# A change to a kernel

A Trainium2 kernel in Tile for eight cores. Each change is traced through the code before it is run; then its result is given, and at the end why.

## The inputs

From the reference program:

~~~python
D_MODEL = 2048
BATCH = 1
SEQ = 256
DEPTH = 2
HEAD_DIM = 128
N_ATTN_HEADS = D_MODEL // (2 * HEAD_DIM)
N_CONV_GROUPS = D_MODEL // (2 * HEAD_DIM)
D_ATTN = N_ATTN_HEADS * HEAD_DIM
D_CONV = N_CONV_GROUPS * HEAD_DIM
D_MIX = D_ATTN + D_CONV
D_IN = 3 * D_ATTN + 3 * D_CONV
SPLIT_POINTS = (D_ATTN, 2 * D_ATTN, 3 * D_ATTN, 3 * D_ATTN + D_CONV, 3 * D_ATTN + 2 * D_CONV)
D_FF = 4 * D_MODEL
CONV_WIDTH = 3
DILATED_CONFIGS = ((128, 1), (512, 4), (2048, 16))
BAND_BLOCK = 128
ROPE_THETA = 10000.0
DEEPNORM_ALPHA = (2 * DEPTH) ** 0.25
DEEPNORM_BETA = (8 * DEPTH) ** -0.25
MOD_SCALE = 0.1
LN_EPS = 1e-5
RMS_EPS = 1e-6
NEG_INF = -1e30
kernel_name = "hymba_dilated_attn_shortconv_deepnorm_adaln"
_drawn_inputs = setup_float32
def setup_float32(seed: int = 0) -> dict:
    key = jax.random.key(0)
    ks = jax.random.split(key, 16)
    f32 = jnp.float32
    col_scale = jnp.ones((D_IN,), f32).at[2 * D_ATTN:3 * D_ATTN].set(DEEPNORM_BETA)
    return {
        "x": jax.random.normal(ks[0], (BATCH, SEQ, D_MODEL), f32),
        "c": jax.random.normal(ks[1], (BATCH, D_MODEL), f32),
        "w_in": jax.random.normal(ks[2], (DEPTH, D_MODEL, D_IN), f32) * (D_MODEL ** -0.5) * col_scale,
        "conv_w": jax.random.normal(ks[3], (DEPTH, CONV_WIDTH, D_CONV), f32) * (CONV_WIDTH ** -0.5),
        "mix_norm_g": 1.0 + 0.02 * jax.random.normal(ks[4], (DEPTH, D_MIX), f32),
        "w_out": jax.random.normal(ks[5], (DEPTH, D_MIX, D_MODEL), f32) * (D_MIX ** -0.5) * DEEPNORM_BETA,
        "w_mod": jax.random.normal(ks[6], (DEPTH, D_MODEL, 6 * D_MODEL), f32) * (D_MODEL ** -0.5) * MOD_SCALE,
        "b_mod": 0.01 * jax.random.normal(ks[7], (DEPTH, 6 * D_MODEL), f32),
        "ln1_g": 1.0 + 0.02 * jax.random.normal(ks[8], (DEPTH, D_MODEL), f32),
        "ln1_b": 0.01 * jax.random.normal(ks[9], (DEPTH, D_MODEL), f32),
        "w_ff1": jax.random.normal(ks[10], (DEPTH, D_MODEL, D_FF), f32) * (D_MODEL ** -0.5) * DEEPNORM_BETA,
        "w_ff2": jax.random.normal(ks[11], (DEPTH, D_FF, D_MODEL), f32) * (D_FF ** -0.5) * DEEPNORM_BETA,
        "ln2_g": 1.0 + 0.02 * jax.random.normal(ks[12], (DEPTH, D_MODEL), f32),
        "ln2_b": 0.01 * jax.random.normal(ks[13], (DEPTH, D_MODEL), f32),
    }
def setup_float32(seed=0):
    import zlib
    import numpy as np
    out = dict(_drawn_inputs(seed))
    spreads = {}
    factors = {'mix_norm_g': 5.493, 'ln1_b': 3.199, 'ln2_b': 3.284}
    for name, (base, spread) in spreads.items():
        noise = np.random.default_rng([zlib.crc32(name.encode()), seed]).standard_normal(out[name].shape)
        drawn = base * np.exp(spread * noise) if base else spread * noise
        out[name] = __import__('jax').numpy.asarray(drawn.astype(out[name].dtype))
    for name, factor in factors.items():
        out[name] = (out[name] * factor).astype(out[name].dtype)
    return out
def setup_inputs():
    return {k: jnp.asarray(v).astype(jnp.bfloat16) for k, v in setup_float32(0).items()}
~~~

## The kernel

This version passes the check below. Parts that the changes do not touch are left out, as marked.

~~~python
import math
import numpy as np
import concourse.bass as bass
from concourse import mybir
BF = mybir.dt.bfloat16
F32 = mybir.dt.float32
ALU = mybir.AluOpType
ACTF = mybir.ActivationFunctionType
ALL8 = ("core_a", "core_b", "hbm")
GROUPS = [list(range(8))]
D = 2048
S = 256
T = 128
L = 2
HD = 128
ALPHA = float((2 * L) ** 0.25)
LN_EPS = 1e-5
RMS_EPS = 1e-6
SCALE = HD ** -0.5
NEG = -1e30
NSLOT = 12
MAXOUT = 4
PW = 2 * (T + 2) + 4
def input_shard_spec():
    return {
        "x": (None, None, ALL8),
        "w_in": (None, None, "core_a"),
        "mix_norm_g": (None, ALL8),
        "w_out": (None, None, ALL8),
        "ln1_g": (None, ALL8),
        "ln1_b": (None, ALL8),
        "w_ff1": (None, None, ALL8),
        "w_ff2": (None, ALL8, None),
    }
# ... lines 35 to 46 left out
    ident = np.eye(128)
# ... lines 48 to 58 left out
def kernel(tc, ins, outs):
# ... lines 60 to 67 left out
    ET = mybir.EngineType
# ... lines 69 to 78 left out
    ):
        st1 = const.tile([20, 256], BF, name="st1")
        st2 = const.tile([16, 256], BF, name="st2")
        tb = const.tile([128, 768], BF, name="tb")
        xt = const.tile([128, 2, 256], BF, name="xt")
        selt = const.tile([128, 4], F32, name="selt")
        gb = const.tile([128, D], BF, name="gb")
        tf = const.tile([128, 384], F32, name="tf")
# ... lines 87 to 100 left out
        ident = tb[:, 0:128]
# ... lines 102 to 105 left out
        am, cm, esc, ebi = (selt[:, i : i + 1] for i in range(4))
        ones = const.tile([128, 128], BF, name="ones")
        nc.vector.memset(ones[:], 1.0)
        zz = const.tile([128, 512], BF, name="zz")
        nc.vector.memset(zz[:], 0.0)
        def warm(n):
            pw = pst.tile([128, 512], F32, name="st")
            for _ in range(n):
                nc.tensor.matmul(pw[:], ones[:], zz[:], start=True, stop=True)
        sgn = const.tile([128, 2], BF, name="sgn")
        nc.vector.memset(sgn[:, 0:1], -1.0 / D)
        nc.vector.memset(sgn[:, 1:2], 1.0 / D)
        epst = const.tile([128, 1], F32, name="epst")
        nc.vector.memset(epst[:], LN_EPS)
        nc.gpsimd.memset(gb[:], 0.0)
        rcp = [const.tile([128, 128], BF, name="rcp%d" % h) for h in range(2)]
        abp = [const.tile([128, 2, 128], BF, name="abp%d" % i) for i in range(3)]
        for a in (*rcp, *abp):
            nc.vector.memset(a[:], 0.0)
        identf = const.tile([128, 128], F32, name="identf")
        nc.vector.tensor_copy(identf[:], ident)
        prm1 = const.tile([128, 2, 20], F32, name="prm1")
        prm2 = const.tile([128, 2, 16], F32, name="prm2")
        def params(stage, prm, n):
            pt0 = pst.tile([128, 2, n], BF, name="st")
            for t in range(2):
                nc.tensor.transpose(pt0[:, t, :], stage[:, t * 128 : (t + 1) * 128], ident[0:n, 0:n])
            nc.vector.tensor_copy(prm[:], pt0[:])
        params(st1, prm1, 20)
        ex = const.tile([128, 2, 8], F32, name="ex")
# ... lines 136 to 138 left out
        cond = const.tile([128, 8, 2], BF, name="cond")
# ... lines 140 to 142 left out
        def lnp(i, l):
            return prm2[:, :, 2 * i + l]
        ubuf, vbuf, mbuf, rbuf = {}, {}, {}, {}
        for h in range(2):
            ubuf[h] = comm.tile([128, 8, PW], BF, name="uall%d" % h)
            mbuf[h] = comm.tile([128, 8, 2 * T], BF, name="mall%d" % h)
            rbuf[h] = comm.tile([128, 8, 2 * T], BF, name="rall%d" % h)
            vbuf[h] = comm.tile([128, 8, PW], BF, name="vall%d" % h)
        abuf = comm.tile([128, 8, 4], BF, name="aball")
# ... lines 152 to 154 left out
        pace = [MAXOUT]
        def stream(dst, src, after=None):
            d = nc.sync.dma_start(out=dst, in_=src)
            if len(chain) >= pace[0]:
                tc.add_manual_dep(d.ins, chain[-pace[0]].ins.name, sync_dep, reason="pace")
            if after is not None:
                tc.add_manual_dep(d.ins, after.ins.name, sync_dep, reason="yield to an exchange")
            chain.append(d)
        def load(src, k, parts=4, after=None):
            w = wp.tile([128, 4096], BF, name="w")
            wv = w[:].rearrange("p (k c) -> p k c", k=k)
            for a in range(0, k, k // parts):
                stream(wv[:, a : a + k // parts], src[:, a : a + k // parts], after if a == 0 else None)
            return wv
        def load_mod(l, v, after=None):
            src = ins["w_mod"][l].rearrange("(k p) (v c) -> p k v c", p=128, v=6)
            return load(src[:, :, v, bass.ds(pid * 256, 256)], 16, after=after)
        def load_in(l, s):
            src = ins["w_in"][l].rearrange("(k p) (s c) -> p k s c", p=128, s=3)
            return load(src[:, :, s, bass.ds((pid % 4) * 256, 256)], 16)
        def load_out(l, after=None):
            return load(ins["w_out"][l].rearrange("(k p) c -> p k c", p=128), 16, after=after)
        def load_ff1(l, j):
            src = ins["w_ff1"][l].rearrange("(k p) c -> p k c", p=128)
            return load(src[:, :, j * 256 : (j + 1) * 256], 16)
        def load_ff2(l, j):
            src = ins["w_ff2"][l].rearrange("(k p) c -> p k c", p=128)
            return load(src[:, :, j * 512 : (j + 1) * 512], 8)
        modt = const.tile([128, L, 6, 2], F32, name="modt")
        def mod_vec(l, v, wv):
            pm = pst.tile([128, 2], F32, name="st")
            for t in range(2):
                for k in range(16):
                    nc.tensor.matmul(
                        pm[:, t : t + 1],
                        wv[:, k, t * 128 : (t + 1) * 128],
                        cond[:, k // 2, k % 2 : k % 2 + 1],
                        start=k == 0,
                        stop=k == 15,
                    )
            m = modt[:, l, v, :]
            b = prm1[:, :, 8 + l * 6 + v]
            if v in (1, 2, 4, 5):
                nc.vector.scalar_tensor_tensor(m, pm[:], 1.0, b, op0=ALU.add, op1=ALU.add)
            else:
                nc.vector.tensor_tensor(m, pm[:], b, op=ALU.add)
        fold = const.tile([128, L, 2, 4, 2], F32, name="fold")
        def fold_vec(l, which, sc, sh):
            g, b = lnp(2 * which, l), lnp(2 * which + 1, l)
            f = fold[:, l, which]
            nc.vector.tensor_tensor(f[:, 0, :], g, sc, op=ALU.mult)
            nc.vector.tensor_tensor(f[:, 1, :], b, sc, op=ALU.mult)
            nc.vector.tensor_tensor(f[:, 1, :], f[:, 1, :], sh, op=ALU.add)
            nc.vector.tensor_scalar(f[:, 2, :], g, ALPHA, None, op0=ALU.mult)
            nc.vector.tensor_scalar(f[:, 3, :], b, ALPHA, None, op0=ALU.mult)
        xres = [const.tile([128, 2, T], F32, name="xres%d" % h) for h in range(2)]
        kT = const.tile([128, 2, S], BF, name="kT")
        vT = const.tile([128, 2, 2, T], BF, name="vT")
        pc = const.tile([128, 2, 2 + S], BF, name="pc")
        nc.vector.memset(pc[:], 0.0)
        wd = const.tile([128, L, 3, 2, 128], BF, name="wd")
        hT = [const.tile([128, 8, T], BF, name="hT%d" % h) for h in range(2)]
        abr = const.tile([128, 4, 256], BF, name="abr")
        def conv_diag(l):
            for i in range(3):
                for g in range(2):
                    nc.scalar.activation(
                        wd[:, l, i, g], ident, ACTF.Identity,
                        scale=prm2[:, g, 10 + 3 * l + i : 11 + 3 * l + i],
                    )
        with tc.collective(replica_groups=GROUPS, shared_outs=shared, sems=20) as cc:
            sems = iter(cc.sems)
            def allgather(dst, src):
                r = next(sems)
                inc = cc.remote_dma_broadcast_einops(
                    dst[:].bitcast(F32), src[:].bitcast(F32), remote_sem=r, repeat="R p f -> S p R f"
                )
                cc.wait_inc(r, inc, acquire=[dst[:]])
            def alltoall(dst, src):
                r = next(sems)
                inc = cc.remote_dma_broadcast_einops(
                    dst[:], src[:], remote_sem=r, rearrange="R p S f -> S p R f"
                )
                cc.wait_inc(r, inc, acquire=[dst[:]])
            def moving(buf, k, n):
                o = (k % 2) * (T + 2)
                return buf[:, k // 2, o : o + n]
            def proj_mm(ps, w, buf, g, n, more):
                for k in range(16):
                    nc.tensor.matmul(
                        ps[:, g, 0:n],
                        w[:, k, g * 128 : (g + 1) * 128],
                        moving(buf, k, n),
                        start=k == 0 and (g == 0 or not more),
                        stop=k == 15 and not more,
                    )
            def ab_copy(ps, s):
                nc.vector.tensor_copy(abp[s % 3][:, :, 0:2], ps[:, :, T : T + 2])
            def ab_rows(s):
                pt = pst.tile([128, 2, 128], BF, name="st")
                for g in range(2):
                    nc.tensor.transpose(pt[:, g, :], abp[s % 3][:, g, :], ident)
                nc.scalar.activation(
                    abr[:, s, :], pt[:].rearrange("p g c -> p (g c)"), ACTF.Identity
                )
            def ab_mm(w, s):
                pa = pst.tile([128, 2, 2], F32, name="st")
                for g in range(2):
                    for k in range(16):
                        nc.tensor.matmul(
                            pa[:, g, :],
                            w[:, k, g * 128 : (g + 1) * 128],
                            abuf[:, k // 2, 2 * (k % 2) : 2 * (k % 2) + 2],
                            start=k == 0,
                            stop=k == 15,
                        )
                nc.vector.tensor_copy(abp[s][:, :, 0:2], pa[:])
            def rank2(ps, s, rows):
                for g in range(2):
                    nc.tensor.matmul(
                        ps[:, g, 0:T],
                        abr[:, s, g * 128 : (g + 1) * 128],
                        rows[:],
                        start=False,
                        stop=g == 1,
                    )
            def rank2_apart(ps, s, rows):
                pc2 = patt.tile([128, 2, T], F32, name="att")
                for g in range(2):
                    nc.tensor.matmul(
                        pc2[:, g], abr[:, s, g * 128 : (g + 1) * 128], rows[:], start=True, stop=True
                    )
                cr = work.tile([128, 2, T], F32, name="cr")
                nc.scalar.activation(cr[:], pc2[:], ACTF.Identity)
                t1 = work.tile([128, 2, T], F32, name="t1")
                nc.vector.tensor_tensor(t1[:], ps[:, :, 0:T], cr[:], op=ALU.add)
                return t1
            def ln_send(ps, gate, f, h, dst, extra=True):
                z = half.tile([128, 2, T], F32, name="z%d" % h)
                zb = half.tile([128, 2, T], BF, name="zb%d" % h)
                zq = half.tile([128, 2, T], BF, name="zq%d" % h)
                for t in range(2):
                    nc.vector.scalar_tensor_tensor(
                        z[:, t, :], ps[:, t, :], gate[:, t : t + 1], xres[h][:, t, :],
                        op0=ALU.mult, op1=ALU.add,
                    )
                    nc.scalar.activation(zq[:, t], z[:, t], ACTF.Square)
                nc.vector.tensor_copy(zb[:], z[:])
                return [None, z, zb, zq, f, extra]
            def ln_scale(st, h):
                _, z, _, _, f, extra = st
                us = half.tile([128, PW], BF, name="us%d" % h)
                uv = us[:, 0 : 2 * T + 4].rearrange("p (t c) -> p t c", t=2)
                for t in range(2):
                    nc.vector.tensor_scalar(
                        uv[:, t, 0:T], z[:, t, :], f[:, 0, t : t + 1], None, op0=ALU.mult
                    )
                if extra:
                    nc.vector.tensor_copy(uv[:, :, T:], f[:, 0:2, :].rearrange("p i t -> p t i"))
                else:
                    nc.vector.memset(uv[:, :, T:], 0.0)
                st[0] = us
            def ln_stats(st, dst):
                us, z, zb, zq, _, _ = st
                pz = pst.tile([128, 2], F32, name="st")
                for i, a in enumerate((zb, zq)):
                    for t in range(2):
                        nc.tensor.matmul(
                            pz[:, i : i + 1], a[:, t, :], sgn[:, i : i + 1], start=t == 0, stop=t == 1
                        )
                ready = nc.vector.tensor_copy(us[:, 2 * T + 4 :].bitcast(F32), pz[:])
                allgather(dst, us)
                return z, ready
            def ln_recv(dst, key):
                s2 = work.tile([128, 2], F32, name="s2")
# ... lines 330 to 335 left out
                var = work.tile([128, 2], F32, name="var")
# ... lines 337 to 344 left out
                cols = half.tile([128, 2], F32, name="cols" + key)
# ... lines 346 to 348 left out
            def ln_rows(rc, key):
                pt = pst.tile([128, T], BF, name="st")
                nc.tensor.transpose(pt[:], rc[:], ident)
                rows = half.tile([128, T], BF, name="rows" + key)
                nc.scalar.activation(rows[:], pt[:], ACTF.Identity)
                return rows
            def ln_bcast(cols, key):
                pb = pst.tile([128, 2, T], F32, name="st")
                for i in range(2):
                    nc.tensor.transpose(
                        pb[:, i, :], cols[:, i : i + 1].broadcast_to([128, 128]), identf[:]
                    )
                bc = half.tile([128, 2, T], F32, name="bc" + key)
                nc.scalar.activation(bc[:], pb[:], ACTF.Identity)
                return bc
            def new_xres(z, bc, f, h):
                rb = bc[:, 0].unsqueeze(1).broadcast_to([128, 2, T])
                nb = bc[:, 1].unsqueeze(1).broadcast_to([128, 2, T])
                nc.gpsimd.tensor_tensor(z[:], z[:], rb, op=ALU.mult)
                nc.gpsimd.tensor_tensor(z[:], z[:], nb, op=ALU.add)
                for t in range(2):
                    nc.gpsimd.tensor_scalar(
                        xres[h][:, t, :], z[:, t, :], f[:, 2, t : t + 1], f[:, 3, t : t + 1],
                        op0=ALU.mult, op1=ALU.add,
                    )
            def attention(l, h, xb):
                cs = cos[:, h * T : (h + 1) * T].unsqueeze(1).broadcast_to([128, 2, T])
                sn = sin[:, h * T : (h + 1) * T].unsqueeze(1).broadcast_to([128, 2, T])
                qr = half.tile([128, 2, T], BF, name="qr%d" % h)
                nb = h + 1
                nk = nb * T
                for s, dst in ((0, qr[:]), (1, kT[:, :, h * T : (h + 1) * T])):
                    t1 = work.tile([128, 2, T], BF, name="t1b")
                    nc.vector.tensor_tensor(t1[:], xb[:, s], cs, op=ALU.mult)
                    t2 = work.tile([128, 2, T], BF, name="t2b")
                    nc.vector.tensor_tensor(t2[:], xb[:, s], sn, op=ALU.mult)
                    yield
                    pr = patt.tile([128, 2, T], F32, name="att")
# ... lines 387 to 391 left out
                for g in range(2):
                    pss = patt.tile([128, nk], F32, name="att")
                    nc.tensor.matmul(pss[:], qr[:, g, :], kT[:, g, 0:nk], start=True, stop=True)
                    sm = work.tile([128, 256], F32, name="sm")
                    mx = work.tile([128, 2], F32, name="mx")
# ... lines 397 to 401 left out
                    p = work.tile([128, 256], BF, name="p")
                    nc.scalar.activation(
                        p[:, 0:nk], sm[:, 0:nk], ACTF.Exp, bias=mx[:, 1:2], scale=SCALE
                    )
                    sc.append(p)
                yield
                pv = patt.tile([128, 2, T], BF, name="att")
                for g in range(2):
                    nc.tensor.transpose(pv[:, g, :], xb[:, 2, g, :], ident)
                nc.vector.tensor_copy(vT[:, :, h, :], pv[:])
                o = 2 + h * T
                nc.vector.tensor_tensor(pc[:, :, o : o + T], xb[:, 1], xb[:, 2], op=ALU.mult)
                yield
                pt = half.tile([128, 2, 2, T], BF, name="pt%d" % h)
                for g in range(2):
                    ppt = patt.tile([128, 2, T], BF, name="att")
                    for b in range(nb):
                        nc.tensor.transpose(ppt[:, b, :], sc[g][:, b * T : (b + 1) * T], ident)
                    nc.vector.tensor_copy(pt[:, g, 0:nb], ppt[:, 0:nb])
                pcv = patt.tile([128, 2, T], F32, name="att")
                for g in range(2):
                    for i in range(3):
                        nc.tensor.matmul(
                            pcv[:, g, :], wd[:, l, i, g], pc[:, g, o - 2 + i : o - 2 + i + T],
                            start=i == 0, stop=i == 2,
                        )
                cv = half.tile([128, 2, T], F32, name="cv%d" % h)
                nc.vector.scalar_tensor_tensor(
                    cv[:], pcv[:], cm, xb[:, 0], op0=ALU.mult, op1=ALU.mult
                )
                yield
                po = [patt.tile([128, T], F32, name="att") for g in range(2)]
                pl = patt.tile([128, 2, T], F32, name="att")
                osel = half.tile([128, 2, T], F32, name="osel%d" % h)
                sq = half.tile([128, 2, T], BF, name="sq%d" % h)
                l2 = half.tile([128, 2, T], BF, name="l2%d" % h)
                for g in range(2):
                    for b in range(nb):
                        nc.tensor.matmul(
                            po[g][:], vT[:, g, b, :], pt[:, g, b, :], start=b == 0, stop=b == nb - 1
                        )
                for b in range(nb):
                    nc.tensor.matmul(pl[:], ones[:], pt[:, :, b, :], start=b == 0, stop=b == nb - 1)
                nc.scalar.activation(l2[:], pl[:], ACTF.Square, scale=esc, bias=ebi)
                for g in range(2):
                    nc.vector.scalar_tensor_tensor(
                        osel[:, g], po[g][:], am, cv[:, g], op0=ALU.mult, op1=ALU.add
                    )
                    nc.scalar.activation(sq[:, g], osel[:, g], ACTF.Square)
                yield
                rr = half.tile([128, 2, T], F32, name="rr%d" % h)
                ms = half.tile([128, 2 * T], BF, name="ms%d" % h)
                for g in range(2):
                    pms = patt.tile([128, T], F32, name="att")
                    nc.tensor.matmul(pms[:], ones[:], sq[:, g], start=True, stop=False)
                    nc.tensor.matmul(pms[:], ones[:], l2[:, g], start=False, stop=True)
                    nc.scalar.activation(rr[:, g], pms[:], ACTF.Ln, scale=1.0 / HD)
                    nc.scalar.activation(rr[:, g], rr[:, g], ACTF.Exp, scale=-0.5)
                    nc.vector.scalar_tensor_tensor(
                        ms[:, g * T : (g + 1) * T], osel[:, g], prm2[:, g, 8 + l : 9 + l], rr[:, g],
                        op0=ALU.mult, op1=ALU.mult,
                    )
                allgather(mbuf[h], ms)
                yield
            pend = {}
            w0, w1_ = load_mod(0, 0), load_mod(0, 1)
            ws = [load_in(0, 0)]
            stream(tb[:, 256:768], b_dram[:, 256:768])
            ws.append(load_in(0, 1))
            stream(tf[:], f_dram[:, :])
            ws.append(load_in(0, 2))
            px = []
            for h in range(2):
                p = patt.tile([128, 2, T], BF, name="att")
# ... lines 476 to 480 left out
            for h in range(2):
                us = half.tile([128, PW], BF, name="us%d" % h)
# ... lines 483 to 488 left out
            for h in range(2):
                us, uv = us0[h]
                for t in range(2):
                    nc.vector.tensor_scalar(
                        uv[:, t, 0:T], px[h][:, t, :],
                        modt[:, 0, 1, t : t + 1], modt[:, 0, 0, t : t + 1],
                        op0=ALU.mult, op1=ALU.add,
                    )
                allgather(ubuf[h], us)
            params(st2, prm2, 16)
            conv_diag(0)
            zin = {}
            bcs = {}
            holds = [None] * 4
            for l in range(L):
                last = l == L - 1
                wm = {v: load_mod(l, v, after=holds[i + 1]) for i, v in enumerate((2, 4, 3))}
                wo = load_out(l)
                pace[0] = 3 if last else MAXOUT
                xb = [half.tile([128, 3, 2, T], BF, name="xb%d" % h) for h in range(2)]
                att = [attention(l, h, xb[h]) for h in range(2)]
                pss = {}
                fin = fold[:, 0, 1]
                def sec_mm(h, s, g):
                    if g == 0:
                        pss[h, s] = pacc.tile([128, 2, T + 2], F32, name="acc")
                    proj_mm(pss[h, s], ws[s], ubuf[h], g, T, l > 0)
                def sec_out(h, s):
                    ps = pss[h, s]
                    if l == 0:
                        nc.scalar.activation(xb[h][:, s], ps[:, :, 0:T], ACTF.Identity)
                    else:
                        rb = bcs[h][:, 0].unsqueeze(1).broadcast_to([128, 2, T])
                        rank2(ps, s, pend[h][0])
                        nc.vector.tensor_tensor(xb[h][:, s], ps[:, :, 0:T], rb, op=ALU.mult)
                def sec(h, s):
                    sec_mm(h, s, 0)
                    sec_mm(h, s, 1)
                    sec_out(h, s)
                def A():
                    next(att[0])
                def B():
                    next(att[1])
                def recv(h):
                    pend[h] = ln_recv(ubuf[h], "u%d" % h)
                def rows(h):
                    pend[h] = (ln_rows(pend[h][0], "u%d" % h), pend[h][1])
                    bcs[h] = ln_bcast(pend[h][1], "u%d" % h)
                def recv(h):
                    pend[h] = ln_recv(ubuf[h], "u%d" % h)
                def rows(h):
                    pend[h] = (ln_rows(pend[h][0], "u%d" % h), pend[h][1])
                    bcs[h] = ln_bcast(pend[h][1], "u%d" % h)
                def M(v):
                    mod_vec(l, v, wm[v])
                def out_mm(h, ps, t):
                    for k in range(16):
                        nc.tensor.matmul(
                            ps[:, t, :],
                            wo[:, k, t * 128 : (t + 1) * 128],
                            mbuf[h][:, k // 2, (k % 2) * T : (k % 2 + 1) * T],
                            start=k == 0,
                            stop=k == 15,
                        )
                if l == 0:
                    sec(0, 0)
                    A()
                    sec(1, 0)
                    A()
                    B()
                    sec(0, 1)
                    A()
                    B()
                    sec_mm(1, 1, 0)
                    A()
                    sec_mm(1, 1, 1)
                    sec_out(1, 1)
                    sec_mm(0, 2, 0)
                    A()
                    B()
                    sec_mm(0, 2, 1)
                    sec_out(0, 2)
                    B()
                    sec_mm(1, 2, 0)
                    A()
                    A()
                    sec_mm(1, 2, 1)
                    A()
                    sec_out(1, 2)
                    B()
                    B()
                    A()
                    M(2)
                    B()
                    B()
                    M(4)
                    B()
                    M(3)
                    warm(5)
                else:
                    recv(0)
                    sec_mm(0, 0, 0)
                    rows(0)
                    sec_mm(0, 0, 1)
                    sec_out(0, 0)
                    A()
                    sec_mm(0, 1, 0)
                    A()
                    sec_mm(0, 1, 1)
                    sec_out(0, 1)
                    A()
                    sec_mm(0, 2, 0)
                    A()
                    sec_mm(0, 2, 1)
                    A()
                    sec_out(0, 2)
                    recv(1)
                    sec_mm(1, 0, 0)
                    A()
                    A()
                    rows(1)
                    sec_mm(1, 0, 1)
                    A()
                    sec_out(1, 0)
                    B()
                    sec_mm(1, 1, 0)
                    A()
                    B()
                    sec_mm(1, 1, 1)
                    sec_out(1, 1)
                    B()
                    new_xres(zin[0], bcs[0], fin, 0)
                    new_xres(zin[1], bcs[1], fin, 1)
                    sec_mm(1, 2, 0)
                    B()
                    sec_mm(1, 2, 1)
                    B()
                    sec_out(1, 2)
                    M(2)
                    B()
                    B()
                    M(4)
                    M(3)
                    B()
                w1 = [load_ff1(l, j) for j in range(4)]
                if last:
                    wm5 = load_mod(l, 5)
                w2 = [load_ff2(l, j) for j in range(3)]
                if not last:
                    wm0 = load_mod(l + 1, 0)
                w2.append(load_ff2(l, 3))
                if not last:
                    wm5 = load_mod(l, 5)
                    wm1 = load_mod(l + 1, 1)
                if not last:
                    wnext = [load_in(l + 1, s) for s in range(3)]
                po = [pacc.tile([128, 2, T], F32, name="acc") for h in range(2)]
                out_mm(0, po[0], 0)
                out_mm(0, po[0], 1)
                if l > 0:
                    B()
                f1 = fold[:, l, 0]
                zf = {}
                st = ln_send(po[0], modt[:, l, 2], f1, 0, vbuf[0])
                fold_vec(l, 0, modt[:, l, 4], modt[:, l, 3])
                ln_scale(st, 0)
                if l > 0:
                    zf[0], _ = ln_stats(st, vbuf[0])
                    warm(4)
                out_mm(1, po[1], 0)
                if l == 0:
                    zf[0], _ = ln_stats(st, vbuf[0])
                out_mm(1, po[1], 1)
                st = ln_send(po[1], modt[:, l, 2], f1, 1, vbuf[1])
                ln_scale(st, 1)
                zf[1], _ = ln_stats(st, vbuf[1])
                if l == 0:
                    nc.gpsimd.dma_start(out=gb[0:1, :], in_=ins["ln2_g"][L - 1 : L, :])
# ... lines 667 to 669 left out
                def f_mm(h, j, g):
                    if g == 0:
                        pf[h, j] = pacc.tile([128, 2, T + 2], F32, name="acc")
                    proj_mm(pf[h, j], w1[j], vbuf[h], g, T + 2 if h == 0 else T, h == 1)
                def f_out(h, j):
                    ps = pf[h, j]
# ... lines 676 to 680 left out
                    r = work.tile([128, 2, T], F32, name="r")
                    rb = bcf[h][:, 0].unsqueeze(1).broadcast_to([128, 2, T])
                    nc.vector.scalar_tensor_tensor(
                        r[:], src[:], 0.0, rb, op0=ALU.max, op1=ALU.mult
                    )
                    nc.scalar.activation(hT[h][:, 2 * j : 2 * j + 2, :], r[:], ACTF.Square)
                def f_recv(h):
                    rws[h] = ln_recv(vbuf[h], "v%d" % h)
                def f_rows(h):
                    rws[h] = (ln_rows(rws[h][0], "v%d" % h), rws[h][1])
                    bcf[h] = ln_bcast(rws[h][1], "v%d" % h)
                warm(4)
                f_recv(0)
                if l == 0:
                    order = [(0, 0), (0, 1), (1, 0), (1, 1), (0, 2), (1, 2), (0, 3), (1, 3)]
                else:
                    order = [(0, 0), (0, 1), (0, 2), (1, 0), (0, 3), (1, 1), (1, 2), (1, 3)]
                b_at = order.index((1, 0))
                for i, (h, j) in enumerate(order):
                    f_mm(h, j, 0)
                    if i == b_at:
                        f_recv(1)
                    if i > 0:
                        ph, pj = order[i - 1]
                        if ph == 0:
                            ab_rows(pj)
                    f_mm(h, j, 1)
                    if h == 0:
# ... lines 709 to 713 left out
                    if i > 0:
                        f_out(*order[i - 1])
                f_out(*order[-1])
                new_xres(zf[0], bcf[0], f1, 0)
                new_xres(zf[1], bcf[1], f1, 1)
                if not last:
                    conv_diag(l + 1)
                fs = [half.tile([128, 8, 2 * T], BF, name="fs%d" % h) for h in range(2)]
                def g_mm(h, j):
                    ps = pacc.tile([128, 4, T], F32, name="acc")
                    for i in range(4):
                        for k in range(8):
                            nc.tensor.matmul(
                                ps[:, i, :],
                                w2[j][:, k, i * 128 : (i + 1) * 128],
                                hT[h][:, k, :],
                                start=k == 0,
                                stop=k == 7,
                            )
                    cp = nc.scalar.activation(
                        fs[h][:, 2 * j : 2 * j + 2, :].rearrange("p s f -> p (s f)"),
                        ps[:].rearrange("p i f -> p (i f)"),
                        ACTF.Identity,
                    )
                    if j == 3:
                        holds[h] = cp
                f2 = fold[:, l, 1]
                def reduce_send(h):
                    ps = pacc.tile([128, 2, T], F32, name="acc")
                    for r in range(8):
                        nc.tensor.matmul(
                            ps[:].rearrange("p t f -> p (t f)"), ident, rbuf[h][:, r, :],
                            start=r == 0, stop=r == 7,
                        )
                    return ln_send(ps, modt[:, l, 5], f2, h, ubuf[h], extra=False)
                if last:
                    mod_vec(l, 5, wm5)
                    nc.vector.tensor_copy(f2[:, 0, :], lnp(2, l))
                def a_send(h):
                    st = reduce_send(h)
                    ln_scale(st, h)
                    return st
                def finish_mm(h):
                    pys = []
                    for c in range(4):
                        py = (pacc if c % 2 else patt).tile(
# ... lines 760 to 768 left out
                def finish(h):
                    rc, cols = ln_recv(ubuf[h], "u%d" % h)
                    yt = half.tile([128, 8, 2 * T], BF, name="fs%d" % h)
# ... lines 772 to 789 left out
                if last:
# ... lines 791 to 795 left out
                    st = a_send(0)
                    g_mm(1, 2)
                    ln_stats(st, ubuf[0])
                    g_mm(1, 3)
                    alltoall(rbuf[1], fs[1])
                    finish(0)
                    st = a_send(1)
                    ln_stats(st, ubuf[1])
                    warm(8)
                    finish(1)
                else:
                    for j in range(4):
                        g_mm(0, j)
                    alltoall(rbuf[0], fs[0])
                    mod_vec(l + 1, 0, wm0)
                    g_mm(1, 0)
                    mod_vec(l, 5, wm5)
                    mod_vec(l + 1, 1, wm1)
                    fold_vec(l, 1, modt[:, l + 1, 1], modt[:, l + 1, 0])
                    abc = half.tile([128, 4], BF, name="abc")
                    nc.vector.tensor_copy(
                        abc[:].rearrange("p (t i) -> p t i", t=2), f2[:, 0:2, :].rearrange("p i t -> p t i")
                    )
                    allgather(abuf, abc)
                    st = a_send(0)
                    g_mm(1, 1)
                    zin[0], holds[2] = ln_stats(st, ubuf[0])
                    g_mm(1, 2)
                    g_mm(1, 3)
                    alltoall(rbuf[1], fs[1])
                    for s in range(3):
                        ab_mm(wnext[s], s)
                    for s in range(3):
                        ab_rows(s)
                    st = a_send(1)
                    zin[1], holds[3] = ln_stats(st, ubuf[1])
                    ws = wnext
~~~

## The check

Each version is built for the chip and then run in the instruction-level simulator with its race detector on. The run must end, and the outputs must be finite and agree with the reference within bounds. A version can fail by a data race, a semaphore race, a deadlock, NaN or inf, wrong values, a read of memory that it has not written, or a refusal by the build. The simulator fills memory that was never written with NaN and refuses most reads of bytes that still belong to an earlier tile. Tile gives a tile its slot at its first write; tiles of one tag take their slots in the order in which the code first writes them, while other ready work may be reordered; a deadlock over slots is found when the kernel is built. The race detector takes semaphore waits and drains, with what follows from them, as order. Queue order serves between TensorE's matmuls and transposes, except in the row-tile case below; on another engine it does not order a compute instruction's write after an earlier compute instruction's read, whatever the distance. It also counts as data races, when nothing orders them, two engines on one PSUM bank and 32-partition quadrant, reads included; two matmuls from different row tiles of one tiling mode into one bank and quadrant; and two Pool instructions in which different Q7 cores both read or both write the same 16 partitions, the cores being counted from each operand's start partition. A wait on an engine's compute instruction covers its earlier compute instructions. Most reads of SBUF or PSUM bytes last written under another tensor's name are refused, padding included.

## Change 1, to the kernel above

~~~diff
--- before.py
+++ after.py
@@ -199,14 +199,16 @@
             else:
                 nc.vector.tensor_tensor(m, pm[:], b, op=ALU.add)
         fold = const.tile([128, L, 2, 4, 2], F32, name="fold")
-        def fold_vec(l, which, sc, sh):
+        def fold_a(l, which, sc):
             g, b = lnp(2 * which, l), lnp(2 * which + 1, l)
             f = fold[:, l, which]
             nc.vector.tensor_tensor(f[:, 0, :], g, sc, op=ALU.mult)
             nc.vector.tensor_tensor(f[:, 1, :], b, sc, op=ALU.mult)
-            nc.vector.tensor_tensor(f[:, 1, :], f[:, 1, :], sh, op=ALU.add)
             nc.vector.tensor_scalar(f[:, 2, :], g, ALPHA, None, op0=ALU.mult)
             nc.vector.tensor_scalar(f[:, 3, :], b, ALPHA, None, op0=ALU.mult)
+        def fold_b(l, which, sh):
+            f = fold[:, l, which]
+            nc.vector.tensor_tensor(f[:, 1, :], f[:, 1, :], sh, op=ALU.add)
         xres = [const.tile([128, 2, T], F32, name="xres%d" % h) for h in range(2)]
         kT = const.tile([128, 2, S], BF, name="kT")
         vT = const.tile([128, 2, 2, T], BF, name="vT")
@@ -239,15 +241,16 @@
             def moving(buf, k, n):
                 o = (k % 2) * (T + 2)
                 return buf[:, k // 2, o : o + n]
-            def proj_mm(ps, w, buf, g, n, more):
-                for k in range(16):
-                    nc.tensor.matmul(
-                        ps[:, g, 0:n],
-                        w[:, k, g * 128 : (g + 1) * 128],
-                        moving(buf, k, n),
-                        start=k == 0 and (g == 0 or not more),
-                        stop=k == 15 and not more,
-                    )
+            def proj_mm(ps, w, buf, part, n, more):
+                for k in range(8 * part, 8 * part + 8):
+                    for g in range(2):
+                        nc.tensor.matmul(
+                            ps[:, g, 0:n],
+                            w[:, k, g * 128 : (g + 1) * 128],
+                            moving(buf, k, n),
+                            start=k == 0 and g == 0,
+                            stop=k == 15 and g == 1 and not more,
+                        )
             def ab_copy(ps, s):
                 nc.vector.tensor_copy(abp[s % 3][:, :, 0:2], ps[:, :, T : T + 2])
             def ab_rows(s):
@@ -413,11 +416,11 @@
                 nc.vector.tensor_tensor(pc[:, :, o : o + T], xb[:, 1], xb[:, 2], op=ALU.mult)
                 yield
                 pt = half.tile([128, 2, 2, T], BF, name="pt%d" % h)
-                for g in range(2):
-                    ppt = patt.tile([128, 2, T], BF, name="att")
+                ppt = patt.tile([128, 2, nb, T], BF, name="att")
+                for g in range(2):
                     for b in range(nb):
-                        nc.tensor.transpose(ppt[:, b, :], sc[g][:, b * T : (b + 1) * T], ident)
-                    nc.vector.tensor_copy(pt[:, g, 0:nb], ppt[:, 0:nb])
+                        nc.tensor.transpose(ppt[:, g, b, :], sc[g][:, b * T : (b + 1) * T], ident)
+                nc.vector.tensor_copy(pt[:, :, 0:nb], ppt[:])
                 pcv = patt.tile([128, 2, T], F32, name="att")
                 for g in range(2):
                     for i in range(3):
@@ -430,33 +433,32 @@
                     cv[:], pcv[:], cm, xb[:, 0], op0=ALU.mult, op1=ALU.mult
                 )
                 yield
-                po = [patt.tile([128, T], F32, name="att") for g in range(2)]
+                po = patt.tile([128, 2, T], F32, name="att")
                 pl = patt.tile([128, 2, T], F32, name="att")
                 osel = half.tile([128, 2, T], F32, name="osel%d" % h)
                 sq = half.tile([128, 2, T], BF, name="sq%d" % h)
                 l2 = half.tile([128, 2, T], BF, name="l2%d" % h)
+                for b in range(nb):
+                    nc.tensor.matmul(pl[:], ones[:], pt[:, :, b, :], start=b == 0, stop=b == nb - 1)
                 for g in range(2):
                     for b in range(nb):
                         nc.tensor.matmul(
-                            po[g][:], vT[:, g, b, :], pt[:, g, b, :], start=b == 0, stop=b == nb - 1
-                        )
-                for b in range(nb):
-                    nc.tensor.matmul(pl[:], ones[:], pt[:, :, b, :], start=b == 0, stop=b == nb - 1)
+                            po[:, g], vT[:, g, b, :], pt[:, g, b, :], start=b == 0, stop=b == nb - 1
+                        )
                 nc.scalar.activation(l2[:], pl[:], ACTF.Square, scale=esc, bias=ebi)
-                for g in range(2):
-                    nc.vector.scalar_tensor_tensor(
-                        osel[:, g], po[g][:], am, cv[:, g], op0=ALU.mult, op1=ALU.add
-                    )
-                    nc.scalar.activation(sq[:, g], osel[:, g], ACTF.Square)
+                nc.vector.scalar_tensor_tensor(
+                    osel[:], po[:], am, cv[:], op0=ALU.mult, op1=ALU.add
+                )
+                nc.scalar.activation(sq[:], osel[:], ACTF.Square)
                 yield
                 rr = half.tile([128, 2, T], F32, name="rr%d" % h)
                 ms = half.tile([128, 2 * T], BF, name="ms%d" % h)
-                for g in range(2):
-                    pms = patt.tile([128, T], F32, name="att")
-                    nc.tensor.matmul(pms[:], ones[:], sq[:, g], start=True, stop=False)
-                    nc.tensor.matmul(pms[:], ones[:], l2[:, g], start=False, stop=True)
-                    nc.scalar.activation(rr[:, g], pms[:], ACTF.Ln, scale=1.0 / HD)
-                    nc.scalar.activation(rr[:, g], rr[:, g], ACTF.Exp, scale=-0.5)
+                pms = patt.tile([128, 2, T], F32, name="att")
+                nc.tensor.matmul(pms[:], ones[:], l2[:], start=True, stop=False)
+                nc.tensor.matmul(pms[:], ones[:], sq[:], start=False, stop=True)
+                nc.scalar.activation(rr[:], pms[:], ACTF.Ln, scale=1.0 / HD)
+                nc.scalar.activation(rr[:], rr[:], ACTF.Exp, scale=-0.5)
+                for g in range(2):
                     nc.vector.scalar_tensor_tensor(
                         ms[:, g * T : (g + 1) * T], osel[:, g], prm2[:, g, 8 + l : 9 + l], rr[:, g],
                         op0=ALU.mult, op1=ALU.mult,
@@ -499,12 +501,11 @@
             conv_diag(0)
             zin = {}
             bcs = {}
-            holds = [None] * 4
+            late = [None]
             for l in range(L):
                 last = l == L - 1
-                wm = {v: load_mod(l, v, after=holds[i + 1]) for i, v in enumerate((2, 4, 3))}
                 wo = load_out(l)
-                pace[0] = 3 if last else MAXOUT
+                wm = {v: load_mod(l, v) for v in (2, 4, 3)}
                 xb = [half.tile([128, 3, 2, T], BF, name="xb%d" % h) for h in range(2)]
                 att = [attention(l, h, xb[h]) for h in range(2)]
                 pss = {}
@@ -551,31 +552,37 @@
                             stop=k == 15,
                         )
                 if l == 0:
-                    sec(0, 0)
-                    A()
-                    sec(1, 0)
-                    A()
-                    B()
-                    sec(0, 1)
+                    sec_mm(0, 0, 0)
+                    sec_mm(0, 0, 1)
+                    sec_out(0, 0)
+                    A()
+                    sec_mm(1, 0, 0)
+                    sec_mm(1, 0, 1)
+                    A()
+                    sec_out(1, 0)
+                    B()
+                    sec_mm(0, 1, 0)
+                    sec_mm(0, 1, 1)
+                    sec_out(0, 1)
                     A()
                     B()
                     sec_mm(1, 1, 0)
                     A()
                     sec_mm(1, 1, 1)
                     sec_out(1, 1)
+                    A()
+                    B()
                     sec_mm(0, 2, 0)
-                    A()
-                    B()
                     sec_mm(0, 2, 1)
                     sec_out(0, 2)
                     B()
                     sec_mm(1, 2, 0)
                     A()
+                    B()
                     A()
                     sec_mm(1, 2, 1)
-                    A()
                     sec_out(1, 2)
-                    B()
+                    A()
                     B()
                     A()
                     M(2)
@@ -583,81 +590,82 @@
                     B()
                     M(4)
                     B()
-                    M(3)
-                    warm(5)
                 else:
                     recv(0)
                     sec_mm(0, 0, 0)
+                    sec_mm(0, 0, 1)
+                    ab_mm(ws[0], 0)
                     rows(0)
-                    sec_mm(0, 0, 1)
+                    ab_rows(0)
+                    late[0] = a_send(1)
                     sec_out(0, 0)
                     A()
+                    zin[1], _ = ln_stats(late[0], ubuf[1])
                     sec_mm(0, 1, 0)
                     A()
+                    ab_mm(ws[1], 1)
                     sec_mm(0, 1, 1)
+                    ab_rows(1)
                     sec_out(0, 1)
                     A()
-                    sec_mm(0, 2, 0)
-                    A()
-                    sec_mm(0, 2, 1)
-                    A()
-                    sec_out(0, 2)
                     recv(1)
                     sec_mm(1, 0, 0)
                     A()
+                    sec_mm(1, 0, 1)
                     A()
                     rows(1)
-                    sec_mm(1, 0, 1)
-                    A()
+                    sec_mm(0, 2, 0)
                     sec_out(1, 0)
                     B()
+                    ab_mm(ws[2], 2)
+                    sec_mm(0, 2, 1)
+                    ab_rows(2)
+                    sec_out(0, 2)
+                    B()
                     sec_mm(1, 1, 0)
                     A()
-                    B()
                     sec_mm(1, 1, 1)
+                    A()
                     sec_out(1, 1)
+                    B()
+                    sec_mm(1, 2, 0)
+                    A()
+                    B()
+                    sec_mm(1, 2, 1)
+                    A()
+                    sec_out(1, 2)
                     B()
                     new_xres(zin[0], bcs[0], fin, 0)
                     new_xres(zin[1], bcs[1], fin, 1)
-                    sec_mm(1, 2, 0)
-                    B()
-                    sec_mm(1, 2, 1)
-                    B()
-                    sec_out(1, 2)
+                    B()
+                    B()
                     M(2)
-                    B()
-                    B()
-                    M(4)
-                    M(3)
                     B()
                 w1 = [load_ff1(l, j) for j in range(4)]
                 if last:
                     wm5 = load_mod(l, 5)
-                w2 = [load_ff2(l, j) for j in range(3)]
-                if not last:
-                    wm0 = load_mod(l + 1, 0)
-                w2.append(load_ff2(l, 3))
+                w2 = [load_ff2(l, j) for j in range(4)]
                 if not last:
                     wm5 = load_mod(l, 5)
                     wm1 = load_mod(l + 1, 1)
+                    wm0 = load_mod(l + 1, 0)
                 if not last:
                     wnext = [load_in(l + 1, s) for s in range(3)]
                 po = [pacc.tile([128, 2, T], F32, name="acc") for h in range(2)]
                 out_mm(0, po[0], 0)
                 out_mm(0, po[0], 1)
-                if l > 0:
-                    B()
                 f1 = fold[:, l, 0]
                 zf = {}
                 st = ln_send(po[0], modt[:, l, 2], f1, 0, vbuf[0])
-                fold_vec(l, 0, modt[:, l, 4], modt[:, l, 3])
+                if l > 0:
+                    B()
+                    M(4)
+                fold_a(l, 0, modt[:, l, 4])
+                M(3)
+                fold_b(l, 0, modt[:, l, 3])
                 ln_scale(st, 0)
-                if l > 0:
-                    zf[0], _ = ln_stats(st, vbuf[0])
-                    warm(4)
+                zf[0], _ = ln_stats(st, vbuf[0])
                 out_mm(1, po[1], 0)
-                if l == 0:
-                    zf[0], _ = ln_stats(st, vbuf[0])
                 out_mm(1, po[1], 1)
                 st = ln_send(po[1], modt[:, l, 2], f1, 1, vbuf[1])
                 ln_scale(st, 1)
@@ -691,10 +699,7 @@
                     bcf[h] = ln_bcast(rws[h][1], "v%d" % h)
                 warm(4)
                 f_recv(0)
-                if l == 0:
-                    order = [(0, 0), (0, 1), (1, 0), (1, 1), (0, 2), (1, 2), (0, 3), (1, 3)]
-                else:
-                    order = [(0, 0), (0, 1), (0, 2), (1, 0), (0, 3), (1, 1), (1, 2), (1, 3)]
+                order = [(0, 0), (0, 1), (1, 0), (0, 2), (1, 1), (0, 3), (1, 2), (1, 3)]
                 b_at = order.index((1, 0))
                 for i, (h, j) in enumerate(order):
                     f_mm(h, j, 0)
@@ -721,22 +726,20 @@
                 fs = [half.tile([128, 8, 2 * T], BF, name="fs%d" % h) for h in range(2)]
                 def g_mm(h, j):
                     ps = pacc.tile([128, 4, T], F32, name="acc")
-                    for i in range(4):
-                        for k in range(8):
+                    for k in range(8):
+                        for i in range(4):
                             nc.tensor.matmul(
                                 ps[:, i, :],
                                 w2[j][:, k, i * 128 : (i + 1) * 128],
                                 hT[h][:, k, :],
-                                start=k == 0,
-                                stop=k == 7,
+                                start=k == 0 and i == 0,
+                                stop=k == 7 and i == 3,
                             )
-                    cp = nc.scalar.activation(
+                    nc.scalar.activation(
                         fs[h][:, 2 * j : 2 * j + 2, :].rearrange("p s f -> p (s f)"),
                         ps[:].rearrange("p i f -> p (i f)"),
                         ACTF.Identity,
                     )
-                    if j == 3:
-                        holds[h] = cp
                 f2 = fold[:, l, 1]
                 def reduce_send(h):
                     ps = pacc.tile([128, 2, T], F32, name="acc")
@@ -807,26 +810,22 @@
                     for j in range(4):
                         g_mm(0, j)
                     alltoall(rbuf[0], fs[0])
-                    mod_vec(l + 1, 0, wm0)
                     g_mm(1, 0)
                     mod_vec(l, 5, wm5)
+                    g_mm(1, 1)
+                    st = reduce_send(0)
+                    g_mm(1, 2)
                     mod_vec(l + 1, 1, wm1)
-                    fold_vec(l, 1, modt[:, l + 1, 1], modt[:, l + 1, 0])
+                    fold_a(l, 1, modt[:, l + 1, 1])
+                    ln_scale(st, 0)
+                    zin[0], _ = ln_stats(st, ubuf[0])
+                    g_mm(1, 3)
+                    alltoall(rbuf[1], fs[1])
+                    mod_vec(l + 1, 0, wm0)
+                    fold_b(l, 1, modt[:, l + 1, 0])
                     abc = half.tile([128, 4], BF, name="abc")
                     nc.vector.tensor_copy(
                         abc[:].rearrange("p (t i) -> p t i", t=2), f2[:, 0:2, :].rearrange("p i t -> p t i")
                     )
                     allgather(abuf, abc)
-                    st = a_send(0)
-                    g_mm(1, 1)
-                    zin[0], holds[2] = ln_stats(st, ubuf[0])
-                    g_mm(1, 2)
-                    g_mm(1, 3)
-                    alltoall(rbuf[1], fs[1])
-                    for s in range(3):
-                        ab_mm(wnext[s], s)
-                    for s in range(3):
-                        ab_rows(s)
-                    st = a_send(1)
-                    zin[1], holds[3] = ln_stats(st, ubuf[1])
                     ws = wnext
~~~

### Trace

1. The diff in order.
 - `fold_vec` splits into `fold_a` (rows 0, 2, 3, half of row 1) and `fold_b` (adds `sh` into row 1).
 - `proj_mm` takes k halves, with g inside and one start per bank.
 - Attention: `ppt`, `po` and `pms` become one `att` tile each, and `pl` and `l2` go first.
 - `holds` and the pace and yield edges go; `wo` loads before `wm`.
 - Both section schedules are reordered. Layer 1 gains `ab_mm`, `ab_rows` and `late[0] = a_send(1)` with its `ln_stats`.
 - `w2`, `wm0`, `wm1` loads are reordered. `M(4)` and `M(3)` move behind `ln_send`.
 - The feed-forward `order` becomes common to both layers.
 - `g_mm` runs k outside i with one start.
 - The tail of layer 0 loses `ab_mm`, `ab_rows`, `a_send(1)` and its stats.

2. `proj_mm`: does `start=k == 0 and g == 0` leave g=1 without a clear? The tile [128, 2, 130] F32 is 1040 bytes, one bank. The Trainium skill's PSUM page says that a first matmul clears the bits of the whole bank on the quadrants it writes, and that a later unflagged matmul overwrites where bits are clear. Trip k=0: g=0 clears and writes; g=1 finds clear bits and overwrites. k=7 and k=8 straddle the two calls, neither flagged; k=15 adds. `rank2` then adds with `start=False`. The columns are disjoint, so the sums are right.

3. `g_mm`: [128, 4, 128] F32 is 2048 bytes, exactly one bank. k=0, i=0 clears; i=1..3 overwrite; k=1..7 add; the stop is at k=7, i=3. Same rule, correct.

4. Attention tiles. `ppt` is at most 2·2·128·2 = 1024 bytes, and `pt[:, :, 0:nb]` has its shape for nb 1 and 2. These bf16 transposes accumulate nothing and no accumulation group is open in `ppt`, so sharing its bank costs nothing. In `po`, g=0 finishes both b trips before g=1 starts, so the second clear touches only bits of a finished group. `pms` is 256 columns, with `l2` then `sq` added. The `osel` operation has one PSUM input, `po`, and `cv` from SBUF, which is legal for VectorE. Bank sharing yields no fault.

5. Do the generator steps still follow their inputs? Both layers call A and B nine times each, as before. The inner lines 387 to 391 are left out, so the count inside the rotary loop cannot be fixed from print. Taking nine resumes with five after that loop, scores are the fifth and the `pv` step the sixth. Layer 0: A's sixth follows `sec_out(0, 2)`, and B's sixth follows `sec_out(1, 2)`. Layer 1: A's sixth follows `sec_out(0, 2)`, and B's fifth already follows `sec_out(1, 2)`. B's ninth in layer 1 sits after `ln_send(po[0], ...)` but before `out_mm(1, ...)`, which reads `mbuf[1]`. The order holds on that reading.

6. Weight slots: could a load wait on a later use? The pool's size is left out. The order is `wo`, `wm`, `ff1`, `ff2`, `wm5`, `wm1`, `wm0`, `wnext`. Layer 0 uses `w2`, `wm5`, `wm1`, `wm0` in that order, and layer 1 starts from `wnext`. No printed use needs a load far beyond an unreleased one. With twelve slots, if `NSLOT` is that count, nothing cycles. Accumulator tiles: at `late[0] = a_send(1)` the tile of `pss[0, 0]` is open and `reduce_send` takes a second. At `sec_mm(0, 2, 0)` the tile of `pss[1, 0]` is open, again two. The feed-forward loop already keeps two open, since `f_out` of the previous pair follows the next `f_mm`.

7. Fold order. `fold_a` in layer 0 follows `M(4)`, and `fold_b` follows `M(3)`; `ln_scale` comes after both. In the tail, `ln_scale(st, 0)` reads `f[:, 0]`, written by `fold_a`, with `extra=False` so row 1 is not read. `abc` is copied after `fold_b`. Every fold reader has its writer.

8. `a_send(1)` in layer 1: which function runs, and with which values? The call stands before layer 1's own `def a_send`, so the name holds the function made in layer 0. It calls `reduce_send(1)`, whose last line is `return ln_send(ps, modt[:, l, 5], f2, h, ubuf[h], extra=False)`. `l` and `f2` are variables of `kernel`, read when the body runs. `f2` was last assigned in layer 0, because layer 1 reaches `f2 = fold[:, l, 1]` only later, so it is still `fold[:, 0, 1]`, as wanted. `l` is the loop variable and is now 1. The gate is therefore `modt[:, 1, 5]`, where `modt[:, 0, 5]` is meant.

9. Who wrote `modt[:, 1, 5]` by then? `modt` is written only through `m = modt[:, l, v, :]` in `mod_vec`. The printed calls before this point give layer 0 its vectors 2, 4, 3 and 5 (`mod_vec(l, 5, wm5)` with l = 0), and layer 1 its 1 and 0. Vectors 0 and 1 of layer 0, which `us0` uses, fall in left-out lines. Vector 5 of layer 1 comes from the `if last:` block, `mod_vec(l, 5, wm5)`, and `wm5` for layer 1 is itself loaded only after the section schedule. No printed line fills the whole of `modt` beforehand. So `ln_send` reads `gate[:, t : t + 1]` from bytes never written, on every schedule: the tile has its slot from earlier vectors, and Tile has no earlier writer of these columns to wait for.

10. What follows: `z[:, t, :] = ps * gate + xres[1]` takes the NaN fill. It would reach `zb`, `zq`, `us` and `ubuf[1]` on all cores, so even if the read itself were let through, values would not be finite. Layer 0's `reduce_send(0)` is clean, since l is 0 there and `mod_vec(l, 5, wm5)` precedes it.

11. Remaining places. Collectives keep one semaphore per call through `next(sems)`, and the number of calls is unchanged. `zin[1]` is set before `new_xres(zin[1], ...)`, and `recv(1)` follows the late `ln_stats`. `ab_mm(ws[0], 0)` reads `abuf`, whose allgather was issued in layer 0. `abp` had its columns zeroed at the start. Nothing else breaks in print.

12. Weighing: PSUM flags, slots and fold order close. The late binding of `l` in the deferred `a_send(1)` is certain and does not depend on timing. The first symptom should be the read of unwritten `modt[:, 1, 5]`. A report of NaN from the same instruction is the near alternative. The forecast is a failure on the unwritten read.

Verdict before the run: it reads memory that it has not written, or goes out of bounds (chance of passing: 4 in 100).

### Result

The version read memory that it had not written, or went out of bounds.

~~~text
concourse.bass_interp.WorkerFailure: Worker process crashed during simulation: 2 (exit code 1), 3 (exit code 1), 4 (exit code 1), 5 (exit code 1), 6 (exit code 1), 7 (exit code 1), 8 (exit code 1)
Worker 2 raised RuntimeError: Attempt to read data for sbuf tensor modt_189 (id: 36) accessed memory that's uninitialized
(The other workers' errors are in this exception's `raised`, and on stderr.)
~~~

## Trying a fix

Steps 8 and 9 found this fault: worker 2's uninitialised read of sbuf tensor modt_189 (id 36) is the gate modt[:, 1, 5] in the deferred a_send(1). The repair must bind layer 0's l when reduce_send is defined; binding f2 there removes the same hidden dependence.

~~~diff
--- before.py
+++ after.py
@@ -742,5 +742,5 @@
                     )
                 f2 = fold[:, l, 1]
-                def reduce_send(h):
+                def reduce_send(h, l=l, f2=f2):
                     ps = pacc.tile([128, 2, T], F32, name="acc")
                     for r in range(8):
~~~

The deferred call now reads modt[:, 0, 5], written by mod_vec(l, 5, wm5) in layer 0, and fold[:, 0, 1]. Calls within their own layer are unchanged. No tile, semaphore or instruction is added. Layer 0's fifth B before the seventh A while score tiles are live was built and run ahead of the unwritten read, but that read stopped the run early, so a fault of the reordered schedules behind it could still show. That risk is moderate. Chance of passing: 81 in 100.

The patched version passed the check.

The run confirms that binding `l` and `f2` at the definition lets the changed kernel pass; the patched version was not run on a chip. The patch cures the fault and gives up nothing of the change. It does not test `f2=f2` alone, which held the right slice already. The "must" of the try is too strict: the deferred call needs layer 0's gate, and handing the layer over as an argument would serve as well (not run). The forecast's "while score tiles are live" rests on left-out lines for the yields. No other printed place needs the same mend.

## Why change 1 failed

The deciding rule is Python's closure lookup, and it comes from the code: a nested function reads an enclosing variable when its body runs, while a default argument is fixed at definition. Before the change the call stood in layer 0's tail, after `mod_vec(l, 5, wm5)` and with `l` equal to 0. A chip would be harmed too: it would scale by leftover bytes, and the code selects the wrong layer's gate whatever they hold (not run).

The trace in hindsight. Step 1 misreads two edits. The pace edges do not go: only `pace[0] = 3 if last else MAXOUT` is removed, and `stream` still adds its pace edge, now at `MAXOUT` throughout. `M(4)` moves behind `ln_send` in layer 1 only; in layer 0 it stays in the section schedule. Neither slip bears on the verdict. Steps 8 and 9 decide it, and they hold. The first result settles the alternative that step 12 kept open: the read itself was refused, before any NaN was reported. Recounted, A and B still resume nine times each per layer, as step 5 says. Step 5 rested on left-out lines for the yields in the rotary loop, and step 6 on a guess that `NSLOT` is the weight pool's count. The patched version keeps everything else from the change and passed, so in the simulator its other edits raised no complaint.

To carry over. When a call to a nested function is moved from the end of one loop iteration into the next, list each enclosing variable its body reads and find its value at the new call; a default argument pins the old one.
